# A change to a kernel

A Trainium2 kernel in Tile for eight cores. Each change is traced through the code before it is run; then its result is given, and at the end why.

## The inputs

From the reference program:

~~~python
D_MODEL = 1024
BATCH = 1
SEQ = 128
DEPTH = 1
DEC_BATCH = 1
DEC_SEQ = 2048
PAST_LEN = 256
GRID_W = 64
MIX_WIDTH = D_MODEL
POOL_WINDOWS = (2, 4, 8, 16)
POOL_WIDTH = MIX_WIDTH // 4
POOL_GROUP = POOL_WIDTH // len(POOL_WINDOWS)
ATTN_WIDTH = MIX_WIDTH - POOL_WIDTH
N_HEADS = 6
HEAD_DIM = ATTN_WIDTH // (2 * N_HEADS)
V_DIM = 2 * HEAD_DIM
IN_WIDTH = POOL_WIDTH + 3 * ATTN_WIDTH
N_EXPERTS = 16
CAPACITY_FACTOR = 2
D_EXPERT = D_MODEL
ROPE_BASE = 10000.0
EPS = 1e-6
Q_BLOCK = 128
kernel_name = "hybrid_pool_diffattn_ec_moe_diffusion_step"
_drawn_inputs = setup_float32
def setup_float32(seed: int = 0) -> dict:
    key = jax.random.key(0)
    ks = jax.random.split(key, 32)
    f32 = jnp.float32
    nrm = lambda k, shape, s: jax.random.normal(k, shape, f32) * s
    D = D_MODEL
    return {
        "x_prompt": nrm(ks[0], (BATCH, SEQ, D), 1.0),
        "x_sample": nrm(ks[1], (DEC_BATCH, DEC_SEQ, D), 1.0),
        "cache_k": nrm(ks[2], (DEC_BATCH, DEPTH, PAST_LEN, N_HEADS, 2, HEAD_DIM), 1.0),
        "cache_v": nrm(ks[3], (DEC_BATCH, DEPTH, PAST_LEN, N_HEADS, V_DIM), 1.0),
        "c": nrm(ks[4], (DEC_BATCH, D), 1.0),
        "c_ctx": nrm(ks[5], (D,), 1.0),
        "norm1_g": 1.0 + nrm(ks[6], (DEPTH, D), 0.02),
        "norm2_g": 1.0 + nrm(ks[7], (DEPTH, D), 0.02),
        "w_ada": nrm(ks[8], (DEPTH, D, 6 * D), 0.5 * D ** -0.5),
        "b_ada": nrm(ks[9], (DEPTH, 6 * D), 0.02),
        "w_in": nrm(ks[10], (DEPTH, D, IN_WIDTH), D ** -0.5),
        "q_norm_g": 1.0 + nrm(ks[11], (DEPTH, HEAD_DIM), 0.02),
        "k_norm_g": 1.0 + nrm(ks[12], (DEPTH, HEAD_DIM), 0.02),
        "lambda_q1": nrm(ks[13], (DEPTH, HEAD_DIM), 0.1),
        "lambda_k1": nrm(ks[14], (DEPTH, HEAD_DIM), 0.1),
        "lambda_q2": nrm(ks[15], (DEPTH, HEAD_DIM), 0.1),
        "lambda_k2": nrm(ks[16], (DEPTH, HEAD_DIM), 0.1),
        "subln_g": 1.0 + nrm(ks[17], (DEPTH, V_DIM), 0.02),
        "w_pool": nrm(ks[18], (DEPTH, len(POOL_WINDOWS), POOL_GROUP, POOL_GROUP), POOL_GROUP ** -0.5),
        "pool_scale": 1.0 + nrm(ks[19], (DEPTH, POOL_WIDTH), 0.1),
        "w_out": nrm(ks[20], (DEPTH, MIX_WIDTH, D), MIX_WIDTH ** -0.5),
        "w_router": nrm(ks[21], (DEPTH, D, N_EXPERTS), D ** -0.5),
        "w_gate": nrm(ks[22], (DEPTH, N_EXPERTS, D, D_EXPERT), D ** -0.5),
        "w_up": nrm(ks[23], (DEPTH, N_EXPERTS, D, D_EXPERT), D ** -0.5),
        "w_down": nrm(ks[24], (DEPTH, N_EXPERTS, D_EXPERT, D), D_EXPERT ** -0.5),
    }
def setup_float32(seed=0):
    import zlib
    import numpy as np
    out = dict(_drawn_inputs(seed))
    spreads = {}
    factors = {'cache_k': 6.348,
     'cache_v': 5.296,
     'norm1_g': 2.875,
     'norm2_g': 8.0,
     'q_norm_g': 8.0,
     'k_norm_g': 3.16,
     'lambda_q1': 8.0,
     'lambda_k1': 8.0,
     'lambda_q2': 8.0,
     'lambda_k2': 8.0,
     'subln_g': 8.0,
     'pool_scale': 4.328}
    for name, (base, spread) in spreads.items():
        noise = np.random.default_rng([zlib.crc32(name.encode()), seed]).standard_normal(out[name].shape)
        drawn = base * np.exp(spread * noise) if base else spread * noise
        out[name] = __import__('jax').numpy.asarray(drawn.astype(out[name].dtype))
    for name, factor in factors.items():
        out[name] = (out[name] * factor).astype(out[name].dtype)
    return out
def setup_inputs():
    return {k: jnp.asarray(v).astype(jnp.bfloat16) for k, v in setup_float32(0).items()}
~~~

## The kernel

This version passes the check below. Parts that the changes do not touch are left out, as marked.

~~~python
import math
import numpy as np
import concourse.bass as bass
from concourse import mybir
from concourse.libnrt import ArmIdentity, get_dma_mask_from_physical
from concourse.kernels.custom_comms.mesh import (
    tile_mesh_allgather_device,
    tile_mesh_reducescatter_device,
)
BF = mybir.dt.bfloat16
F16 = mybir.dt.float16
F32 = mybir.dt.float32
I32 = mybir.dt.int32
U32 = mybir.dt.uint32
AF = mybir.ActivationFunctionType
OP = mybir.AluOpType
AX = mybir.AxisListType
ALL8 = [list(range(8))]
CORE = ("core_a", "core_b", "hbm")
EPS = 1e-6
NT = 272
LAM0 = 0.8 - 0.6
def input_shard_spec():
    return {
        "w_ada": (None, None, CORE),
        "b_ada": (None, CORE),
        "w_gate": (None, CORE, None, None),
        "w_up": (None, CORE, None, None),
        "w_down": (None, CORE, None, None),
    }
def _consts():
# ... lines 32 to 63 left out
    def pool_mat(T, w):
        left = w // 2
        right = w - 1 - left
        tt = np.arange(T)
        lo = np.maximum(tt - left, 0)
        hi = np.minimum(tt + right, T - 1) + 1
        m = np.zeros((T, T), np.float32)
        for i in range(T):
            m[i, lo[i] : hi[i]] = 1.0 / (hi[i] - lo[i])
            m[i, i] -= 1.0
        return m
# ... lines 75 to 105 left out
    c["tri"] = (p[:, None] < p[None, :]).astype(np.float16)
    c["iota"] = np.broadcast_to(np.arange(256, dtype=np.float16)[None], (128, 256)).copy()
    tv = np.zeros((128, 17, 3), np.float32)
    for cc in range(16):
# ... lines 110 to 120 left out
def kernel(tc, ins, outs):
    nc = tc.nc
    pid = nc.partition_id()
    V, S, P, G, Y = nc.vector, nc.scalar, nc.tensor, nc.gpsimd, nc.sync
    CN = {k: nc.inline_tensor(v, name="cst_" + k) for k, v in _consts().items()}
    modall = nc.dram_tensor("modall", [8, 2, 768], F32)
    h2all = nc.dram_tensor("h2all", [8 * NT, 1024], BF)
    affall = nc.dram_tensor("affall", [8, 16, NT], F32)
    yds = [nc.dram_tensor("yds%d" % h, [2048, 256], BF) for h in range(4)]
    ydp = [nc.dram_tensor("ydp%d" % h, [128, 256], BF) for h in range(4)]
    def bcast(ap1d, n, parts=128):
        return ap1d.rearrange("(o n) -> o n", o=1).broadcast_to([parts, n])
    S.preload_act_table_set("natural_log_exp_and_others")
    base = tc.alloc_tile_pool(name="base", bufs=1, side="left")
    def cload(name, shape, dt, pool=base, eng=None):
        t = pool.tile(shape, dt, name="t_" + name)
        (eng or Y).dma_start(out=t[:], in_=CN[name][:])
        return t
    kv = tc.alloc_tile_pool(name="kv", bufs=1, side="right")
    ph1 = tc.alloc_tile_pool(name="ph1", bufs=1, side="right")
    wk1 = tc.alloc_tile_pool(name="wk1", bufs=2, side="right")
    px_ = tc.alloc_tile_pool(name="pmix", bufs=1, side="left")
    xkp = tc.alloc_tile_pool(name="xkp", bufs=1, side="left")
    mo1 = tc.alloc_tile_pool(name="modp", bufs=1, side="left")
    cc2 = mo1.tile([128, 2, 8], BF, name="cc2")
    Y.dma_start(out=cc2[:, 0, :], in_=ins["c"][0, :].rearrange("(p j) -> p j", j=8))
    Y.dma_start(out=cc2[:, 1, :], in_=ins["c_ctx"][:].rearrange("(p j) -> p j", j=8))
    wada = mo1.tile([128, 8, 768], BF, name="wada")
# ... lines 149 to 151 left out
    bada = mo1.tile([2, 768], BF, name="bada")
    S.dma_start(out=bada[:], in_=bcast(ins["b_ada"][0, :], 768, 2))
    xt = base.tile([128, 3, 1024], BF, name="xt")
    xs_in = ins["x_sample"][0]
    xp_in = ins["x_prompt"][0]
    cmat = base.tile([128, 3, 128], F16, name="cmat")
    S.dma_start(out=cmat[:], in_=CN["cmat"][:])
    S.dma_start(out=xt[:, 0:2, :], in_=xs_in[bass.ds(pid * 256, 256), :].rearrange("(c p) d -> p c d", p=128))
    S.dma_start(out=xt[0:16, 2, :], in_=xp_in[bass.ds(pid * 16, 16), :])
# ... lines 161 to 168 left out
    rowt = ph1.tile([24, 128], BF, name="rowt")
    G.memset(rowt[:], 0.0)
    S.dma_start(out=rowt[0:8, :], in_=ins["norm1_g"][0, :].rearrange("(j p) -> j p", p=128))
    for k, nme in ((8, "q_norm_g"), (9, "k_norm_g")):
        S.dma_start(out=rowt[k : k + 1, :].rearrange("o (h d) -> o h d", h=2), in_=ins[nme][0:1, :].rearrange("o (h d) -> o h d", h=1).broadcast_to([1, 2, 64]))
    S.dma_start(out=rowt[10:11, :], in_=ins["subln_g"][0:1, :])
    S.dma_start(out=rowt[16:24, :], in_=ins["norm2_g"][0, :].rearrange("(j p) -> j p", p=128))
    S.dma_start(out=rowt[11:13, :], in_=ins["pool_scale"][0, :].rearrange("(j p) -> j p", p=128))
    win = ph1.tile([128, 8, 2560], BF, name="win")
# ... lines 178 to 180 left out
    rope = ph1.tile([128, 2, NT], F32, name="rope")
# ... lines 182 to 185 left out
    KT = kv.tile([128, 8, 12, NT], F16, name="KT")
    KC = kv.tile([128, 12, 256], F16, name="KC")
    VS = kv.tile([128, 8, 2, 6, 130], F16, name="VS")
    VC = kv.tile([128, 2, 6, 130], F16, name="VC")
    VP = kv.tile([128, 6, 130], F16, name="VP")
    QA = kv.tile([128, 12 * NT + 16], F16, name="QA")
    QA3 = QA[:, 0 : 12 * NT].rearrange("p (i t) -> p i t", t=NT)
    mixT = base.tile([128, 8, NT], F16, name="mixT")
    eps = base.tile([128, 1], F32, name="eps")
    V.memset(eps[:], EPS)
    ps = tc.alloc_tile_pool(name="ps1", bufs=2, space=bass.MemoryType.PSUM)
    modr = ph1.tile([16, 768], F32, name="modr")
    with tc.high_priority():
        sc = mo1.tile([128, 2, 8], F16, name="sc")
        se = mo1.tile([128, 2, 8], F32, name="se")
# ... lines 201 to 204 left out
        mrow = mo1.tile([2, 768], F32, name="mrow")
        pm0 = ps.tile([128, 512], F32, name="z", bufs=4)
        pm1 = ps.tile([128, 512], F32, name="ssq")
# ... lines 208 to 214 left out
    ph2 = tc.alloc_tile_pool(name="ph2", bufs=1, side="left")
    ss = base.tile([128, 4], F32, name="ss")
    rstd = base.tile([128, 4], F32, name="rstd")
    NR = (128, 128, 48)
    diags = []
    G.memset(ss[:], 1.0)
    for ch in range(3):
        n = NR[ch]
        jk = wk1.tile([128, 1024], BF, name="jk", bufs=1)
# ... lines 224 to 226 left out
    for ch in range(3):
        n = NR[ch]
        dg = ph1.tile([128, 128], F16, name="dg%d" % ch)
        V.tensor_scalar(dg[:n], ident[:n], rstd[:n, ch : ch + 1], None, OP.mult)
        diags.append(dg)
    xnT = xkp.tile([128, 8, 304], F32, name="xk", tag="xk")
    for j in range(8):
        px = ps.tile([128, 512], F32, name="rot")
# ... lines 235 to 237 left out
        if j % 2:
            S.copy(xnT[:, j, :], px[:, 0:304])
        else:
            V.tensor_copy(xnT[:, j, :], px[:, 0:304])
    prow = ps.tile([128, 1024], BF, name="ssq")
    identb = ph1.tile([128, 128], BF, name="identb")
    G.tensor_copy(identb[:], ident)
    P.transpose(prow[:, 0:24], rowt[:], identb[0:24, 0:24])
    cols = base.tile([128, 24], F32, name="cols")
# ... lines 247 to 251 left out
    pmc = ps.tile([128, 512], F32, name="ssq")
    for i in range(6):
        P.transpose(pmc[:, i * 16 : i * 16 + 16], modr[:, i * 128 : i * 128 + 128], ident32[0:16, 0:16])
    modc = ph1.tile([128, 2, 8, 6], F32, name="modc")
    modf = modc[:].rearrange("p s r i -> p s (r i)")
    s1 = ph1.tile([128, 2, 8], F32, name="s1")
    hT = ph1.tile([128, 8, 304], F16, name="hT")
    with tc.high_priority():
# ... lines 260 to 262 left out
        for j in range(8):
            if j % 2 == 0:
                S.activation(hT[:, j, 0:256], xnT[:, j, 0:256], AF.Identity, scale=s1[:, 0, j : j + 1], bias=modf[:, 0, j : j + 1])
            else:
                V.tensor_scalar(hT[:, j, 0:256], xnT[:, j, 0:256], s1[:, 0, j : j + 1], modf[:, 0, j : j + 1], OP.mult, OP.add)
        for E, a, b, s in ((G, 256, 288, 1), (V, 288, 304, 0)):
# ... lines 269 to 272 left out
    m2c = base.tile([128, 2, 8], F32, name="m2c")
    sh2c = base.tile([128, 2, 8], F32, name="sh2c")
# ... lines 275 to 277 left out
    cosg = ph1.tile([128, 2, NT], F32, name="cosg")
    sinq = ph1.tile([128, NT], F32, name="sinq")
    rotg = ph1.tile([128, 2, 128], F16, name="rotg")
# ... lines 281 to 285 left out
    bands = px_.tile([128, 4, 2, 256], F16, name="bands")
    bandc = px_.tile([48, 4, NT], F16, name="bandc")
    wpb = px_.tile([128, 2, 128], BF, name="wpb")
    pt = px_.tile([128, 3, 256], F16, name="pt")
    ck = ph2.tile([128, 2, 768], BF, name="ck")
    cv = ph2.tile([128, 2, 768], BF, name="cv")
    lamv = ph2.tile([1, 4, 64], BF, name="lamv")
# ... lines 293 to 295 left out
    for r in range(4, 8):
        kz = V.memset(KT[64:128, r : r + 1].rearrange("p r i t -> p (r i t)").bitcast(F32), 0.0)
        tc.add_manual_dep(
# ... lines 299 to 315 left out
    kob = xkp.tile([128, 8, 304], F32, name="kob", tag="xk")
    kown = kob[0:64].rearrange("p a b -> p (a b)").bitcast(F16)[:, 0 : 12 * NT].rearrange("p (i t) -> p i t", t=NT)
    vown = ph2.tile([128, 2, 6, 130], F16, name="vown")
    vpo = ph2.tile([16, 6, 130], F16, name="vpo")
# ... lines 320 to 322 left out
    def cache_k():
        for c in range(2):
            for q in range(2):
                pk = ps.tile([128, 1024], BF, name="z", bufs=4)
                for i in range(6):
                    P.transpose(pk[0:64, i * 128 : i * 128 + 128], ck[:, c, (6 * q + i) * 64 : (6 * q + i) * 64 + 64], identb[:])
                (S.copy if q else V.tensor_copy)(KC[0:64, 6 * q : 6 * q + 6, c * 128 : c * 128 + 128], pk[0:64, 0:768].rearrange("p (i t) -> p i t", i=6))
    st = {}
    def qk_a(m):
        z = ps.tile([128, 512], F32, name="z", bufs=4)
        for j in range(8):
            P.matmul(z[:, 0:NT], win[:, j, 256 + m * 128 : 384 + m * 128], hT[:, j, 0:NT], start=(j == 0), stop=(j == 7))
        sq = wk1.tile([128, NT], F16, name="sq")
        S.activation(sq[:], z[:, 0:NT], AF.Square, scale=1.0 / 16)
        st[m] = (z, sq)
    def qk_b(m):
        z, sq = st[m]
        w = 1 if m >= 6 else 0
        pm = ps.tile([128, 512], F32, name="ssq")
        P.matmul(pm[:, 0:NT], blk4, sq[:], start=True, stop=True)
        rs = wk1.tile([128, NT], F32, name="rs")
        S.activation(rs[:], pm[:, 0:NT], AF.Ln, bias=eps[:])
        S.activation(rs[:], rs[:], AF.Exp, scale=-0.5)
        zn = wk1.tile([128, NT], F16, name="zn")
        V.tensor_tensor(zn[:], z[:, 0:NT], rs[:], OP.mult)
        t1 = wk1.tile([128, NT], F16, name="t1")
        G.tensor_tensor(t1[:], zn[:], cosg[:, w], OP.mult)
        st[m] = (zn, t1)
    def qk_c(m):
        zn, t1 = st.pop(m)
        isk = m >= 6
        h = m % 6
        pr = ps.tile([128, 512], F32, name="rot")
        P.matmul(pr[:, 0:NT], rotg[:, 1 if isk else 0], zn[:], start=True, stop=True)
        t2 = wk1.tile([128, NT], F16, name="t2")
        V.tensor_tensor(t2[:], pr[:, 0:NT], rope[:, 1] if isk else sinq[:], OP.mult)
        dst = kown if isk else QA3
        for n in range(2):
            V.tensor_tensor(dst[0:64, 2 * h + n, :], t1[64 * n : 64 * n + 64], t2[64 * n : 64 * n + 64], OP.add)
    def qk_chunks(ms, after={}):
        k = len(ms)
        for x in range(k + 2):
            if x < k:
                qk_a(ms[x])
            if 1 <= x <= k:
                qk_b(ms[x - 1])
            if x >= 2:
                qk_c(ms[x - 2])
                after.get(ms[x - 2], lambda: None)()
    def v_part(ch):
        n = NR[ch]
        a = ch * 128
        pv = ps.tile([128, 512], F32, name="z", bufs=4)
        for j in range(8):
            P.matmul(pv[:n], hT[:, j, a : a + n], win[:, j, 1792:2304], start=(j == 0), stop=(j == 7))
        pw = ps.tile([128, 512], F32, name="z", bufs=4)
        for j in range(8):
            P.matmul(pw[:n, 0:256], hT[:, j, a : a + n], win[:, j, 2304:2560], start=(j == 0), stop=(j == 7))
        dv = vown[:, ch] if ch < 2 else vpo[:]
        n = 128 if ch < 2 else 16
        S.copy(dv[:, 0:4, 0:128], pv[0:n].rearrange("p (h d) -> p h d", d=128))
        S.copy(dv[:, 4:6, 0:128], pw[0:n, 0:256].rearrange("p (h d) -> p h d", d=128))
    def p_part(ch):
        n = NR[ch]
        a = ch * 128
        pp = ps2.tile([128, 512], F32, name="s2")
        for j in range(8):
            P.matmul(pp[:n, 0:256], hT[:, j, a : a + n], win[:, j, 0:256], start=(j == 0), stop=(j == 7))
        S.copy(pt[:n, ch, :], pp[:n, 0:256])
    VSf = VS[:].rearrange("p r c h d -> p r (c h d)")
    VPf = VP[:].rearrange("p h d -> p (h d)")
    def pass1(h):
        late = None
        for qc in range(2):
            mx = px_.tile([128, 2, 5], F32, name="mx", bufs=3)
            for b in range(5):
                w = 512 if b < 4 else 256
                for n in range(2):
                    i = 2 * h + n
                    s1p = ps2.tile([128, 512], F32, name="s1")
                    rhs = KT[:, 2 * b : 2 * b + 2, i, 0:256] if b < 4 else KC[:, i, :]
                    P.matmul(s1p[:, 0:w], QA3[:, i, qc * 128 : qc * 128 + 128], rhs, start=True, stop=True)
                    V.reduce_max(mx[:, n, b : b + 1], s1p[:, 0:w], AX.X)
# ... lines 406 to 408 left out
            nm = px_.tile([128, 2], F16, name="nm", bufs=3)
            V.tensor_reduce(nm[:], mx[:], AX.X, OP.max, negate=True)
            def late(qc=qc, nm=nm):
                mp = ps2.tile([128, 512], F32, name="s1")
                for n in range(2):
                    P.matmul(mp[64:65, n * 128 : n * 128 + 128], nm[:, n : n + 1], ident, start=True, stop=True, skip_group_check=True)
                V.tensor_copy(QA3[64:65, 2 * h : 2 * h + 2, qc * 128 : qc * 128 + 128], mp[64:65, 0:256].rearrange("p (n q) -> p n q", n=2))
# ... lines 416 to 419 left out
    with tc.collective(replica_groups=ALL8, shared_outs=[KT[0:64], VSf, VPf], sems=4) as cc:
        ik = []
        def send_k(g):
            hs = slice(6 * g, 6 * g + 6)
            ik.append(cc.remote_dma_broadcast_einops(KT[0:64, :, hs], kown[:, hs], remote_sem=cc.sems[g], repeat="R p h t -> S p R h t"))
        iv = []
        def send_v():
            v_part(1)
            iv.append(cc.remote_dma_broadcast_einops(VSf, vown[:].rearrange("p c h d -> p (c h d)"), remote_sem=cc.sems[2], repeat="R p f -> S p R f"))
# ... lines 429 to 432 left out
        ps1 = tc.alloc_tile_pool(name="psA", bufs=1, space=bass.MemoryType.PSUM)
        ps2 = tc.alloc_tile_pool(name="psB", bufs=3, space=bass.MemoryType.PSUM)
        i2 = cc.remote_dma_broadcast_einops(VPf, vpo[:].rearrange("p h d -> p (h d)"), remote_sem=cc.sems[3], repeat="R p f -> S (R p) f")
        for g in range(2):
            cc.wait_inc(cc.sems[g], ik[g], acquire=[KT[0:64, :, 6 * g : 6 * g + 6]])
        p1 = pass1(0)
        for ch in range(3):
# ... lines 440 to 444 left out
        lt = ph2.tile([1, 2, 64], F32, name="lt")
        G.tensor_tensor(lt[:, 0], lamv[:, 0], lamv[:, 1], OP.mult)
        G.tensor_tensor(lt[:, 1], lamv[:, 2], lamv[:, 3], OP.mult)
        le = ph2.tile([1, 2], F32, name="le")
        V.tensor_reduce(le[:], lt[:], AX.X, OP.add)
        S.activation(le[:], le[:], AF.Exp)
        nl1 = ph2.tile([1, 1], F32, name="nl1")
        V.tensor_tensor(nl1[:], le[:, 1:2], le[:, 0:1], OP.subtract)
        V.tensor_scalar(nl1[:], nl1[:], -LAM0, None, OP.add)
        onesr = base.tile([1, 128], F32, name="onesr")
        G.memset(onesr[:], 1.0)
        pnl = ps2.tile([128, 512], F32, name="s2")
        P.matmul(pnl[:, 0:1], onesr[:], nl1[:], start=True, stop=True)
        nlam = base.tile([128, 1], F32, name="nlam")
        V.tensor_copy(nlam[:], pnl[:, 0:1])
        cc.wait_inc(cc.sems[2], iv[0], acquire=[VSf])
        cc.wait_inc(cc.sems[3], i2, acquire=[VPf])
    wk1.release()
    ph1.release()
# ... lines 464 to 476 left out
    identb2 = base.tile([128, 128], BF, name="identb2")
    G.tensor_copy(identb2[:], ident)
    mid = tc.alloc_tile_pool(name="mid", bufs=1, side="left")
    mbs = mid.tile([128, 4, 1024], F32, name="mbs")
    cb = mid.tile([128, 2, 16], F32, name="cb")
    wr2 = mid.tile([128, 2, 8, 16], F32, name="wr2")
    aff = mid.tile([128, 3, 16], F32, name="aff")
    affT = mid.tile([16, NT], F32, name="affT")
    w0 = tc.alloc_tile_pool(name="w0", bufs=1, side="left")
    W = {}
    wsrc = {"g": "w_gate", "u": "w_up", "d": "w_down"}
    def load_w(nm, pool, after=None):
        t = pool.tile([128, 8, 1024], BF, name="w" + nm)
        src = ins[wsrc[nm[0]]][0, int(nm[1])].rearrange("(j p) n -> p j n", p=128)
        for q in range(2):
            d = Y.dma_start(out=t[:, 4 * q : 4 * q + 4], in_=src[:, 4 * q : 4 * q + 4])
            if after is not None:
                sync_after(d, after)
        W[nm] = t
    def sync_after(d, after):
        tc.add_manual_dep(
            d.ins, after.ins.name,
            mybir.DependencyInfo(mybir.DependencyClass.Sync, mybir.DependencyReason.DATA),
            reason="keeps the DMA queues free for the exchange",
        )
    load_w("g0", w0)
    wo = tc.alloc_tile_pool(name="wo", bufs=1, side="left")
    wout = wo.tile([128, 8, 1024], BF, name="wout")
    g2b = wo.tile([128, 1024], BF, name="g2b")
    wrb = wo.tile([128, 8, 16], BF, name="wrb")
    pat = tc.alloc_tile_pool(name="pat", bufs=1, side="left")
    at = tc.alloc_tile_pool(name="att", bufs=3, side="left")
    def extra():
        for gp in range(2):
            pb = ps2.tile([128, 512], F32, name="s1")
# ... lines 512 to 517 left out
            pl = pat.tile([128, NT], F16, name="pl")
            V.tensor_copy(pl[:], pb[:, 0:NT])
            yield
            pq = ps2.tile([128, 512], F32, name="s1")
# ... lines 522 to 524 left out
        kp = pat.tile([64, 12, 128], F16, name="kp")
        G.tensor_copy(kp[:].rearrange("p i (r t) -> p i r t", r=8), KT[0:64, :, :, 256:272].rearrange("p r i t -> p i r t"))
        cko = pat.tile([128, 12, 64], BF, name="cko")
        yield
        for q in range(2):
            pk = ps2.tile([128, 1024], F16, name="s1")
# ... lines 531 to 535 left out
        cvo = pat.tile([128, 6, 128], BF, name="cvo")
        G.tensor_copy(cvo[:], VP[:, :, 0:128])
        Y.dma_start(out=outs[3][0, 0], in_=cvo[:])
        psc4 = ps2.tile([128, 512], F32, name="s1")
# ... lines 540 to 543 left out
        pmx = pat.tile([128, 3], F32, name="pmx")
        V.tensor_reduce(pmx[:], sc3, AX.X, OP.max, negate=True)
        yield
        pe = pat.tile([128, 3, 128], F32, name="pe")
        psm = pat.tile([128, 3], F32, name="psm")
# ... lines 549 to 552 left out
        lsel = pat.tile([128, 1], F32, name="lsel")
        V.scalar_tensor_tensor(lsel[:], nlam[:], pmk[:, 0:1], pmk[:, 1:2], OP.mult, OP.add)
        V.tensor_scalar(psm[:], psm[:], lsel[:], None, OP.mult)
        pa = pat.tile([128, 3, 128], F16, name="pa")
# ... lines 557 to 560 left out
        ppt = ps2.tile([128, 1024], F16, name="s1")
        for b in range(3):
            P.transpose(ppt[:, b * 128 : b * 128 + 128], pa[:, b], ident)
        paT = pat.tile([128, 3, 128], F16, name="paT")
# ... lines 565 to 567 left out
        pov = ps2.tile([128, 512], F32, name="s1")
# ... lines 569 to 573 left out
        pon = pat.tile([128, 2, 128], F16, name="pon")
        pov_s = pat.tile([128, 2, 128], F32, name="pov_s")
        pos_ = pat.tile([128, 2], F32, name="pos_")
        poj = pat.tile([128, 128], F32, name="poj")
# ... lines 578 to 586 left out
        pot = ps2.tile([128, 1024], F16, name="s1")
# ... lines 588 to 591 left out
    O = {}
    pts = {}
    def scores(g):
        h, kc = g // 18, g % 18
        s2 = ps2.tile([128, 512], F32, name="s2")
        for n in range(2):
            i = 2 * h + n
            hf = (kc % 2) * 128
            lh = KT[:, kc // 2, i, hf : hf + 128] if kc < 16 else KC[:, i, hf : hf + 128]
            P.matmul(s2[:, n * 256 : n * 256 + 256], lh, QA3[:, i, 0:256], start=True, stop=True)
        pt2 = at.tile([128, 512], F16, name="pt2")
        S.activation(pt2[:], s2[:], AF.Exp)
        pts[g] = pt2
    def values(g):
        h, kc = g // 18, g % 18
        if kc == 0:
            O[h] = [ps1.tile([128, 512], F32, name="o%d" % n) for n in range(2)]
        pt2 = pts.pop(g)
        vv = VS[:, kc // 2, kc % 2, h, 0:129] if kc < 16 else VC[:, kc % 2, h, 0:129]
        for n in range(2):
            for qc in range(2):
                P.matmul(O[h][n][:, qc * 129 : qc * 129 + 129], pt2[:, n * 256 + qc * 128 : n * 256 + qc * 128 + 128], vv, start=(kc == 0 and qc == 0), stop=(kc == 17), skip_group_check=True)
    def finish(h):
        Oh = O.pop(h)
        osb = at.tile([128, 2, 258], F32, name="osb", bufs=2)
        S.copy(osb[:, 0], Oh[0][:, 0:258])
        V.tensor_copy(osb[:, 1], Oh[1][:, 0:258])
        rc = at.tile([128, 2, 2], F32, name="rc")
        V.reciprocal(rc[:], osb[:].rearrange("p n (q d) -> p n q d", d=129)[:, :, :, 128])
        V.tensor_scalar(rc[:, 1, :], rc[:, 1, :], nlam[:], None, OP.mult)
        oc = at.tile([128, 2, 128], F32, name="oc")
        os_ = at.tile([128, 2], F32, name="os")
        oj = at.tile([128, 128], F32, name="oj")
# ... lines 625 to 630 left out
        on = at.tile([128, 2, 128], F16, name="on")
# ... lines 632 to 634 left out
    def finish_t(h, on):
        tp = ps2.tile([128, 1024], F16, name="s2")
        for qc in range(2):
            P.transpose(tp[:, qc * 128 : qc * 128 + 128], on[:, qc], ident)
        V.tensor_scalar(mixT[:, 2 + h, 0:256], tp[:, 0:256], slg, 1.0 - LAM0, OP.mult, OP.mult)
# ... lines 640 to 643 left out
    def load_mod(t, s, pn):
        f = t[:].rearrange("p a b -> p (a b)")
        Y.dma_start(out=f[:, 0:256], in_=bcast(modall[2, s, 512:768], 256, pn))
        Y.dma_start(
            out=f[:, 256:4096].rearrange("p (r f) -> p r f", r=5),
            in_=modall[3:8, s, :].rearrange("(o r) f -> o r f", o=1).broadcast_to([pn, 5, 768]),
        )
    load_mod(mbs, 0, 128)
    def between(h):
        if h == 1:
            zt = mid.tile([128, 512], BF, name="zt")
# ... lines 655 to 662 left out
        if h == 1:
# ... lines 664 to 666 left out
            wrf = at.tile([128, 8, 16], F32, name="wrf", bufs=1)
            G.tensor_copy(wrf[:], wrb[:])
            crow = at.tile([1, 2, 16], F32, name="crow", bufs=1)
            for s in range(2):
                pc = ps2.tile([128, 512], F32, name="s1")
# ... lines 672 to 674 left out
            pc = ps2.tile([128, 512], F32, name="s1")
            P.matmul(pc[:, 0:32], onesr[:], crow[:].rearrange("p s e -> p (s e)"), start=True, stop=True)
            V.tensor_copy(cb[:].rearrange("p s e -> p (s e)"), pc[:, 0:32])
    NEXT = (1, 1, 1, 1, 1, 2, 1, 2, 1, 2, 1, 2, 1, 2, 1, 1, 1, 1)
    nxt = iter(())
    done = None
    for g in range(110):
        if g < 108:
            if g % 18 == 0:
                for _ in nxt:
                    pass
                nxt = pass1(g // 18 + 1) if g < 90 else iter(())
            scores(g)
            for _ in range(NEXT[g % 18]):
# ... lines 689 to 700 left out
    for ch in range(2):
        for hf in range(2):
            po[ch, hf] = ps2.tile([128, 512], F32, name="s2" if (ch, hf) == (1, 1) else "s1")
    def proj(j):
        for ch in range(2):
            for hf in range(2):
                P.matmul(po[ch, hf][:], mixT[:, j, ch * 128 : ch * 128 + 128], wout[:, j, hf * 512 : hf * 512 + 512], start=(j == 0), stop=(j == 7))
# ... lines 708 to 715 left out
    x1p = tc.alloc_tile_pool(name="x1p", bufs=1, side="right")
    mbg = x1p.tile([16, 1024], F32, name="mbg")
    Y.dma_start(out=mbg[:, 0:256], in_=bcast(modall[6, 1, 512:768], 256, 16))
    Y.dma_start(out=mbg[:, 256:1024], in_=bcast(modall[7, 1, :], 768, 16))
    w1 = tc.alloc_tile_pool(name="w1", bufs=1, side="right")
    op = tc.alloc_tile_pool(name="outp", bufs=2, side="left")
    mbp = op.tile([16, 3, 1024], F32, name="mbp", bufs=1)
# ... lines 723 to 736 left out
    def oa(ch):
        n = NR2[ch]
        a = ch * 128
        mb = mbs if ch < 2 else mbp
        if ch == 2:
            for hf in range(2):
                po[2, hf] = ps.tile([128, 512], F32, name="po2")
                for j in range(8):
                    P.matmul(po[2, hf][:n], mixT[:, j, a : a + n], wout[:, j, hf * 512 : hf * 512 + 512], start=(j == 0), stop=(j == 7))
        x1 = op.tile([128, 1024], F32, name="x1", bufs=3)
        for hf in range(2):
            cs = slice(hf * 512, hf * 512 + 512)
            V.tensor_tensor(x1[:n, cs], po[ch, hf][:n], mb[:n, 0, cs], OP.mult)
            (G if hf else V).tensor_tensor(x1[:n, cs], x1[:n, cs], xt[:n, ch, cs], OP.add)
        s2s = op.tile([128, 1], F32, name="s2s", bufs=3)
        h2b = x1p.tile([128, 1024], BF, name="h2b", bufs=3)
# ... lines 753 to 756 left out
    def ob(ch):
        n = NR2[ch]
        a = ch * 128
        sp = 0 if ch < 2 else 1
        x1, s2s, h2b = X1[ch]
        x1T = op.tile([128, 8, 128], F32, name="x1T")
        for q in range(2):
            tp = ps.tile([128, 4, 128], F32, name="tp", bufs=1 + 1)
# ... lines 765 to 767 left out
            if q:
                S.copy(x1T[:, 4 * q : 4 * q + 4, 0:n], tp[:, :, 0:n])
            else:
                V.tensor_copy(x1T[:, 4 * q : 4 * q + 4, 0:n], tp[:, :, 0:n])
        lg = ps.tile([128, 512], F32, name="lg")
        for j in range(8):
            P.matmul(lg[:n, 0:16], x1T[:, j, 0:n], wr2[:, sp, j, :], start=(j == 0), stop=(j == 7))
        l2 = op.tile([128, 16], F32, name="l2")
        V.scalar_tensor_tensor(l2[:n], lg[:n, 0:16], s2s[:n], cb[:n, sp, :], OP.mult, OP.add)
        nm2 = op.tile([128, 1], F32, name="nm2")
        V.tensor_reduce(nm2[:n], l2[:n], AX.X, OP.max, negate=True)
        sm2 = op.tile([128, 1], F32, name="sm2")
# ... lines 780 to 782 left out
        tq = ps.tile([128, 512], F32, name="lg")
        P.transpose(tq[0:16, 0:n], aff[:n, ch, :], ident32[:n, :n])
        V.tensor_copy(affT[:, a : a + n], tq[0:16, 0:n])
    def oc_(ch):
        n = NR2[ch]
        a = ch * 128
        x1, s2s, h2b = X1[ch]
        mb = mbs if ch < 2 else mbp
        tm = op.tile([128, 1024], F32, name="tm", bufs=1)
        for hf in range(2):
            cs = slice(hf * 512, hf * 512 + 512)
            V.scalar_tensor_tensor(tm[:n, cs], x1[:n, cs], s2s[:n], mb[:n, 2, cs], OP.mult, OP.mult)
            (V if hf else G).tensor_tensor(h2b[:n, cs], tm[:n, cs], mb[:n, 1, cs], OP.add)
        return h2b
    def od(ch):
        n = NR2[ch]
        a = ch * 128
        x1, s2s, h2b = X1[ch]
        x1b = op.tile([128, 1024], BF, name="x1b")
        S.copy(x1b[:n], x1[:n])
        for q in range(4):
            yo = yds[q][bass.ds(pid * 256 + a, n), :] if ch < 2 else ydp[q][bass.ds(pid * 16, 16), :]
            S.dma_start(out=yo, in_=x1b[:n, q * 256 : q * 256 + 256])
    with tc.collective(replica_groups=ALL8, shared_outs=[h2v[0], affall[:]], sems=2) as cc:
        oa(0)
        oa(1)
        ps2.release()
        ps1.release()
        ps = tc.alloc_tile_pool(name="ps3", bufs=2, space=bass.MemoryType.PSUM)
        ob(0)
        i0 = cc.remote_dma_broadcast_einops(h2v[0], oc_(0)[:], remote_sem=cc.sems[0], repeat="R p d -> S (R p) d")
        oa(2)
        ob(1)
        ob(2)
        i4 = cc.remote_dma_broadcast_einops(affall[:], affT[:], remote_sem=cc.sems[1], repeat="R e t -> S R e t")
        hb1 = oc_(1)
        hb2 = oc_(2)
        for ch in range(3):
            od(ch)
        cc.wait_inc(cc.sems[1], i4, acquire=[affall[:]])
        cc.wait_inc(cc.sems[0], i0, acquire=[h2v[0]])
    op.release()
    wo.release()
    sl = tc.alloc_tile_pool(name="sel", bufs=1, side="left")
    bc = sl.tile([128, 8, 256], F32, name="bc")
    bp = sl.tile([2, 8, 16], F32, name="bp")
    for e in range(2):
        row = affall[:, bass.ds(pid * 2 + e, 1), :]
        bcd = (Y if e else S).dma_start(out=bc[64 * e : 64 * e + 64], in_=row[:, :, 0:256].rearrange("r o t -> o r t").broadcast_to([64, 8, 256]))
    bpd = Y.dma_start(out=bp[:], in_=affall[:, bass.ds(pid * 2, 2), 256:272].rearrange("r e t -> e r t"))
    with tc.collective(replica_groups=ALL8, shared_outs=[h2v[1], h2v[2]], sems=2) as cc:
        i1 = cc.remote_dma_broadcast_einops(h2v[1], hb1[:], remote_sem=cc.sems[0], repeat="R p d -> S (R p) d")
        sync_after(cc.last_trigger, bpd)
        i2 = cc.remote_dma_broadcast_einops(h2v[2], hb2[:16], remote_sem=cc.sems[1], repeat="R p d -> S (R p) d")
        cc.wait_inc(cc.sems[0], i1, acquire=[h2v[1]])
        cc.wait_inc(cc.sems[1], i2, acquire=[h2v[2]])
    ps.release()
    ps = tc.alloc_tile_pool(name="ps4", bufs=1, space=bass.MemoryType.PSUM)
    cand, sel2, sel2f, tri, iot, tok = scst
    blk1 = scst2
    ones = sl.tile([128, 128], F16, name="ones")
    V.memset(ones[:], 1.0)
    thr = sl.tile([128, 1], I32, name="thr")
    bas = sl.tile([128, 1], I32, name="bas")
    V.memset(bas[:], 0)
    msk = sl.tile([128, 2048], F16, name="msk")
    SPL = 1088
    cnt = sl.tile([128, 1], F32, name="cnt")
    gef = sl.tile([128, 1], F16, name="gef")
    stp = sl.tile([128, 1], I32, name="stp")
    bcf = bc[:].rearrange("p r t -> p (r t)")
    pg = ps.tile([128, 512], F32, name="pgate")
    cn2 = sl.tile([128, 1], F32, name="cn2")
    nxt = sl.tile([128, 1], I32, name="nxt")
    V.tensor_tensor(thr[:], bas[:], cand[:, 0:1], OP.bitwise_or)
    for it, sft in enumerate((24, 18, 12, 6, 0)):
        V.tensor_scalar(msk[:, 0:SPL], bcf[:, 0:SPL], thr[:].bitcast(F32), None, OP.is_ge)
        S.activation(msk[:, 0:SPL], msk[:, 0:SPL], AF.Identity, accum_out=cn2[:])
        V.tensor_scalar(msk[:, SPL:], bcf[:, SPL:], thr[:].bitcast(F32), 0.0, OP.is_ge, OP.add, accum_out=cnt[:])
        if it < 4:
            V.tensor_tensor(nxt[:], bas[:], cand[:, it + 1 : it + 2], OP.bitwise_or)
        gi = V.tensor_scalar(gef[:], cnt[:], cn2[:], 255.5, OP.add, OP.is_ge)
        pn = ps.tile([128, 512], F32, name="pn")
        P.matmul(pn[:, 0:1], blk1[:], gef[:], start=True, stop=True)
        V.tensor_scalar(stp[:], pn[:, 0:1], -1.0, float(1 << sft), OP.add, OP.mult)
        if it < 4:
            V.tensor_tensor(thr[:], nxt[:], stp[:], OP.bitwise_or)
        V.tensor_tensor(bas[:], bas[:], stp[:], OP.bitwise_or)
        for c in range(4 * it, min(4 * it + 4, 17)):
            if c < 16:
                mm = P.matmul(pg[:, 2 * c : 2 * c + 2], bcf[:, c * 128 : c * 128 + 128], sel2f[:], start=True, stop=True)
            else:
                mm = P.matmul(pg[:, 32:34], bp[:].rearrange("p r t -> p (r t)"), ident32[0:2, 0:2], start=True, stop=True)
            sync_after(mm, gi)
    atk = sl.tile([128, 2, 17], F32, name="atk")
    S.copy(atk[:].rearrange("p e c -> p c e"), pg[:, 0:34].rearrange("p (c e) -> p c e", e=2))
    V.tensor_scalar(msk[:], bcf, bas[:].bitcast(F32), None, OP.is_ge)
    bpf = bp[:].rearrange("p r t -> p (r t)")
    m8 = sl.tile([2, 16], F32, name="m8")
    rep = sl.tile([2, 128], F32, name="rep")
    V.max(m8[:, 0:8], bpf)
    V.match_replace(rep[:], m8[:, 0:8], bpf, -1.0)
    V.max(m8[:, 8:16], rep[:])
    mkp = sl.tile([2, 128], F16, name="mkp")
    V.tensor_scalar(mkp[:], bpf, m8[:, 15:16], None, OP.is_ge)
    pm = ps.tile([128, 512], F32, name="pm")
    for c in range(16):
        P.matmul(pm[:, 2 * c : 2 * c + 2], msk[:, c * 128 : c * 128 + 128], sel2[:], start=True, stop=True)
    P.matmul(pm[:, 32:34], mkp[:], ident[0:2, 0:2], start=True, stop=True)
    mt = sl.tile([128, 2, 17], F16, name="mt")
    V.tensor_copy(mt[:].rearrange("p e c -> p c e"), pm[:, 0:34].rearrange("p (c e) -> p c e", e=2))
    mtf = mt[:].rearrange("p e c -> p (e c)")
    pp1 = ps.tile([128, 512], F32, name="pp1")
    P.matmul(pp1[:, 0:34], tri[:], mtf, start=True, stop=True)
    pp2 = ps.tile([128, 512], F32, name="pp2")
    P.matmul(pp2[:, 0:34], ones[:], mtf, start=True, stop=True)
    tot = sl.tile([128, 2, 17], F32, name="tot")
    V.tensor_copy(tot[:].rearrange("p e c -> p (e c)"), pp2[:, 0:34])
    cum = sl.tile([128, 2, 17], F32, name="cum")
    on1 = sl.tile([128, 17], F32, name="on1")
    V.memset(on1[:], 1.0)
    V.memset(cum[:], 0.0)
    for e in range(2):
        V.tensor_tensor_scan(cum[:, e, 0:16], on1[:, 0:16], tot[:, e, 0:16], 0.0, OP.mult, OP.add)
    V.tensor_tensor(cum[:, :, 0:16], cum[:, :, 0:16], tot[:, :, 0:16], OP.subtract)
    pos = sl.tile([128, 2, 17], F32, name="pos")
    posf = pos[:].rearrange("p e c -> p (e c)")
    V.scalar_tensor_tensor(posf, pp1[:, 0:34], 1.0, cum[:].rearrange("p e c -> p (e c)"), OP.add, OP.add)
    V.tensor_tensor(posf, posf, mtf, OP.mult)
    V.tensor_scalar(posf, posf, -1.0, None, OP.add)
    vals = sl.tile([128, 2, 17, 5], BF, name="vals")
    glo = sl.tile([128, 2, 17], F32, name="glo")
    for e in range(2):
        G.tensor_copy(vals[:, e, :, 0:3], tok[:].rearrange("p (c k) -> p c k", k=3))
    G.tensor_copy(vals[:, :, :, 3], atk[:])
    G.tensor_tensor(glo[:], atk[:], vals[:, :, :, 3], OP.subtract)
    G.tensor_copy(vals[:, :, :, 4], glo[:])
    gidx = sl.tile([128, 6], I32, name="gidx")
    yidx = sl.tile([128, 6], I32, name="yidx")
    gat = sl.tile([128, 6], F32, name="gat")
    gtm = sl.tile([128, 6, 5], F32, name="gtm")
    G.memset(gtm[:], 0.0)
    CK = [((3 * e, 128, 0), (3 * e + 1, 128, 128), (3 * e + 2, 16, 256)) for e in range(2)]
    xgs = {}
    for e in range(2):
        pr = ps.tile([128, 512], F32, name="pr%d" % e)
        for c in range(17):
            ns = 256 if c < 16 else 16
            o1 = sl.tile([128, 256], F16, name="o1", bufs=3)
            V.tensor_scalar(o1[:, 0:ns], iot[:, 0:ns], pos[:, e, c : c + 1], None, OP.is_equal)
            if c < 16:
                for hf in range(2):
                    P.matmul(pr[:, 5 * hf : 5 * hf + 5], o1[:, hf * 128 : hf * 128 + 128], vals[:, e, c, :], start=(c == 0 and hf == 0), stop=(c == 15), skip_group_check=True)
            else:
                P.matmul(pr[0:16, 10:15], o1[:, 0:16], vals[:, e, c, :], start=False, stop=True, skip_group_check=True)
        k = slice(3 * e, 3 * e + 3)
        V.tensor_copy(gtm[:, 3 * e : 3 * e + 2, :], pr[:, 0:10].rearrange("p (k f) -> p k f", f=5))
        V.tensor_copy(gtm[0:16, 3 * e + 2, :], pr[0:16, 10:15])
        V.scalar_tensor_tensor(gidx[:, k], gtm[:, k, 1], 16.0, gtm[:, k, 0], OP.mult, OP.add)
        V.scalar_tensor_tensor(yidx[:, k], gtm[:, k, 2], 16.0, gtm[:, k, 0], OP.mult, OP.add)
        V.tensor_tensor(gat[:, k], gtm[:, k, 3], gtm[:, k, 4], OP.add)
        for kk, n, a in CK[e]:
            xg = sl.tile([128, 1024], BF, name="xg", bufs=5)
            xgs[kk] = xg
            gd = G.indirect_dma_start(
                out=xg[:n], out_offset=None, in_=h2all[:, :],
                in_offset=bass.IndirectOffsetOnAxis(ap=gidx[:n, kk : kk + 1].bitcast(U32), axis=0),
            )
    ps.release()
    for nm in ("g1", "u1", "d1"):
        load_w(nm, w1, after=gd)
    ex = tc.alloc_tile_pool(name="ex", bufs=2, side="left")
    psx = tc.alloc_tile_pool(name="ps5", bufs=2, space=bass.MemoryType.PSUM)
    hids = []
    xeTs = []
    def turn(e):
        xeT = ex.tile([128, 8, NT], BF, name="xeT")
        xeTs.append(xeT)
        for k, n, a in CK[e]:
            xg = xgs[k]
            for q in range(2):
                tp = psx.tile([128, 4, 256], BF, name="tp")
                for kk in range(4):
                    j = 4 * q + kk
                    P.transpose(tp[:, kk, 0:n], xg[:n, j * 128 : j * 128 + 128], identb2[:n, :n])
                V.tensor_copy(xeT[:, 4 * q : 4 * q + 4, a : a + n], tp[:, :, 0:n])
    def hidden(e):
        xeT = xeTs[e]
        hid = ex.tile([128, 8, NT], BF, name="hid")
        hids.append(hid)
        for f in range(8):
            pg = psx.tile([128, 512], F32, name="pg")
            pu = psx.tile([128, 512], F32, name="pu")
            for wt, t in ((W["g%d" % e], pg), (W["u%d" % e], pu)):
                for j in range(8):
                    P.matmul(t[:, 0:NT], wt[:, j, f * 128 : f * 128 + 128], xeT[:, j, :], start=(j == 0), stop=(j == 7))
            sg = ex.tile([128, NT], F32, name="sg")
            S.activation(sg[:], pg[:, 0:NT], AF.Silu)
            V.tensor_tensor(hid[:, f, :], sg[:], pu[:, 0:NT], OP.mult)
    last = {}
    def down(e, q0, nq):
        w = 256 * nq
        cs = slice(q0 * 256, q0 * 256 + w)
        for k, n, a in CK[e][::-1]:
            yb = ex.tile([128, 512], BF, name="yb", bufs=3)
            gb = mbs[:, 3] if n == 128 else mbg[:]
            py = psx.tile([128, 512], F32, name="py")
            for f in range(8):
                P.matmul(py[:n, 0:w], hids[e][:, f, a : a + n], W["d%d" % e][:, f, cs], start=(f == 0), stop=(f == 7))
            V.scalar_tensor_tensor(yb[:n, 0:w], py[:n, 0:w], gat[:n, k : k + 1], gb[:n, cs], OP.mult, OP.mult)
            for q in range(q0, q0 + nq):
                sd = G.indirect_dma_start(
                    out=(yds if n == 128 else ydp)[q][:, :], out_offset=bass.IndirectOffsetOnAxis(ap=yidx[:n, k : k + 1].bitcast(U32), axis=0),
                    in_=yb[:n, (q - q0) * 256 : (q - q0) * 256 + 256], in_offset=None, compute_op=OP.add,
                )
                last[q, k] = sd
                if n == 128:
                    if k % 3 == 0:
                        tc.declare_no_dep(sd.ins, last[q, k + 1].ins, reason="an expert's slots name distinct rows")
                    if e == 1:
                        for k0 in (0, 1):
                            sync_after(sd, last[q, k0])
    turn(0)
    hidden(0)
    turn(1)
    down(0, 0, 2)
    down(0, 2, 2)
    hidden(1)
    def halves(t, n):
        f = t[:].rearrange("p a b -> p (a b)")
        return [f[:, i * 4096 : i * 4096 + 4096].rearrange("p (r f) -> p r f", r=8) for i in range(n)]
    rcv = halves(w0.tile([128, 8, 1024], BF, name="wg0"), 2) + halves(w1.tile([128, 8, 1024], BF, name="wu0"), 2)
    rcp = ex.tile([128, 1024], BF, name="rcp", bufs=1)
    fall = halves(w1.tile([128, 8, 1024], BF, name="wg1"), 2) + halves(w1.tile([128, 8, 1024], BF, name="wu1"), 2)
    falp = ex.tile([128, 1024], BF, name="falp", bufs=1)
    fo = ex.tile([128, 4, 512], BF, name="fo", bufs=1)
    fp = ex.tile([16, 1024], BF, name="fp", bufs=1)
    incs = {}
    def cq(q, n=1):
        return slice(q * 256, q * 256 + 256 * n)
    def a2a(cc, q, sem):
        i0 = cc.remote_dma_broadcast_einops(rcv[q], yds[q][:].rearrange("(q two) d -> q (two d)", two=2), remote_sem=sem, rearrange="R (S p) f -> S p R f")
        for k0 in (3, 4):
            sync_after(cc.last_trigger, last[q, k0])
        i1 = cc.remote_dma_broadcast_einops(rcp[:, cq(q)], ydp[q][:], remote_sem=sem, rearrange="R (S p) f -> S (R p) f")
        incs[q] = i0 + i1
    def fold(q):
        pa_ = psx.tile([128, 512], F32, name="pu" if q % 2 else "pg")
        for R in range(8):
            P.matmul(pa_[:], identb2[:], rcv[q][:, R, :], start=(R == 0), stop=(R == 7))
        V.tensor_copy(fo[:, q, 0:256], pa_[:, 0:256])
        S.copy(fo[:, q, 256:512], pa_[:, 256:512])
        pc_ = psx.tile([128, 512], F32, name="py")
        P.matmul(pc_[0:16, 0:256], fsel[:], rcp[:, cq(q)], start=True, stop=True)
        V.tensor_copy(fp[:, cq(q)], pc_[0:16, 0:256])
    ident_of = [ArmIdentity(k, n=512) for k in range(512)]
    def send0(cc, q, sem):
        for arm in tc.SwitchCoreId([mybir.EngineType.Pool], n=512):
            r = arm.logical % 8
            chip = int(arm) - int(arm) % 8
            peers = [ident_of[chip + k] for k in range(8)]
            root = [k for k in peers if k.logical % 8 == 0][0]
            masks = [get_dma_mask_from_physical(int(k) % 128, int(root) % 128) for k in peers]
            m = masks[int(arm) % 8]
            kw = dict(remote_sem=sem, pid=root.pa.pnc, routing_id=root.pa.rid, dma_engine_mask=m)
            cc.remote_dma(fall[q][:, r, :], fo[:, q, :], **kw)
            if q == 3:
                cc.remote_dma(falp[16 * r : 16 * r + 16, :], fp[:], **kw)
            if r == 0:
                cc.wait_inc(sem, (1 + (q == 3)) * sum(bin(x).count("1") for x in masks), acquire=[fall[q]] + ([falp[:]] if q == 3 else []))
    def store(q):
        with tc.If(pid == 0):
            for two in range(2):
                Y.dma_start(
                    out=outs[1][0].rearrange("(r p two) d -> two p r d", r=8, two=2)[two][:, :, cq(q)],
                    in_=fall[q][:, :, two * 256 : two * 256 + 256],
                )
            if q == 3:
                Y.dma_start(out=outs[0][0], in_=falp[:])
    with tc.collective(replica_groups=ALL8, shared_outs=rcv + [rcp[:], falp[:]] + fall, sems=8) as cc:
        def fold_send(q):
            cc.wait_inc(cc.sems[q], incs[q], acquire=[rcv[q], rcp[:, cq(q)]])
            fold(q)
            send0(cc, q, cc.sems[4 + q])
            store(q)
        for q in range(4):
            down(1, q, 1)
            if q:
                a2a(cc, q - 1, cc.sems[q - 1])
        fold_send(0)
        a2a(cc, 3, cc.sems[3])
        for q in range(1, 4):
            fold_send(q)
    psx.release()
    ex.release()
    sl.release()
    w0.release()
    mid.release()
    px_.release()
    base.release()
    w1.release()
    x1p.release()
~~~

## The check

Each version is built for the chip and then run in the instruction-level simulator with its race detector on. The run must end, and the outputs must be finite and agree with the reference within bounds. A version can fail by a data race, a semaphore race, a deadlock, NaN or inf, wrong values, a read of memory that it has not written, or a refusal by the build. The simulator fills memory that was never written with NaN and refuses most reads of bytes that still belong to an earlier tile. Tile gives a tile its slot at its first write; tiles of one tag take their slots in the order in which the code first writes them, while other ready work may be reordered; a deadlock over slots is found when the kernel is built. The race detector takes semaphore waits and drains, with what follows from them, as order. Queue order serves between TensorE's matmuls and transposes, except in the row-tile case below; on another engine it does not order a compute instruction's write after an earlier compute instruction's read, whatever the distance. It also counts as data races, when nothing orders them, two engines on one PSUM bank and 32-partition quadrant, reads included; two matmuls from different row tiles of one tiling mode into one bank and quadrant; and two Pool instructions in which different Q7 cores both read or both write the same 16 partitions, the cores being counted from each operand's start partition. A wait on an engine's compute instruction covers its earlier compute instructions. Most reads of SBUF or PSUM bytes last written under another tensor's name are refused, padding included.

## Change 1, to the kernel above

~~~diff
--- before.py
+++ after.py
@@ -1005,8 +1005,6 @@
     turn(0)
     hidden(0)
     turn(1)
-    down(0, 0, 2)
-    down(0, 2, 2)
     hidden(1)
     def halves(t, n):
         f = t[:].rearrange("p a b -> p (a b)")
@@ -1015,8 +1013,6 @@
     rcp = ex.tile([128, 1024], BF, name="rcp", bufs=1)
     fall = halves(w1.tile([128, 8, 1024], BF, name="wg1"), 2) + halves(w1.tile([128, 8, 1024], BF, name="wu1"), 2)
     falp = ex.tile([128, 1024], BF, name="falp", bufs=1)
-    fo = ex.tile([128, 4, 512], BF, name="fo", bufs=1)
-    fp = ex.tile([16, 1024], BF, name="fp", bufs=1)
     incs = {}
     def cq(q, n=1):
         return slice(q * 256, q * 256 + 256 * n)
@@ -1030,11 +1026,11 @@
         pa_ = psx.tile([128, 512], F32, name="pu" if q % 2 else "pg")
         for R in range(8):
             P.matmul(pa_[:], identb2[:], rcv[q][:, R, :], start=(R == 0), stop=(R == 7))
-        V.tensor_copy(fo[:, q, 0:256], pa_[:, 0:256])
-        S.copy(fo[:, q, 256:512], pa_[:, 256:512])
+        V.tensor_copy(fall[q][:, 0, 0:256], pa_[:, 0:256])
+        S.copy(fall[q][:, 0, 256:512], pa_[:, 256:512])
         pc_ = psx.tile([128, 512], F32, name="py")
         P.matmul(pc_[0:16, 0:256], fsel[:], rcp[:, cq(q)], start=True, stop=True)
-        V.tensor_copy(fp[:, cq(q)], pc_[0:16, 0:256])
+        V.tensor_copy(falp[0:16, cq(q)], pc_[0:16, 0:256])
     ident_of = [ArmIdentity(k, n=512) for k in range(512)]
     def send0(cc, q, sem):
         for arm in tc.SwitchCoreId([mybir.EngineType.Pool], n=512):
@@ -1045,11 +1041,12 @@
             masks = [get_dma_mask_from_physical(int(k) % 128, int(root) % 128) for k in peers]
             m = masks[int(arm) % 8]
             kw = dict(remote_sem=sem, pid=root.pa.pnc, routing_id=root.pa.rid, dma_engine_mask=m)
-            cc.remote_dma(fall[q][:, r, :], fo[:, q, :], **kw)
-            if q == 3:
-                cc.remote_dma(falp[16 * r : 16 * r + 16, :], fp[:], **kw)
-            if r == 0:
-                cc.wait_inc(sem, (1 + (q == 3)) * sum(bin(x).count("1") for x in masks), acquire=[fall[q]] + ([falp[:]] if q == 3 else []))
+            if r:
+                cc.remote_dma(fall[q][:, r, :], fall[q][:, 0, :], **kw)
+                if q == 3:
+                    cc.remote_dma(falp[16 * r : 16 * r + 16, :], falp[0:16, :], **kw)
+            else:
+                cc.wait_inc(sem, (1 + (q == 3)) * sum(bin(x).count("1") for x in masks[1:]), acquire=[fall[q]] + ([falp[:]] if q == 3 else []))
     def store(q):
         with tc.If(pid == 0):
             for two in range(2):
@@ -1066,10 +1063,12 @@
             send0(cc, q, cc.sems[4 + q])
             store(q)
         for q in range(4):
-            down(1, q, 1)
+            if q == 3:
+                fold_send(0)
+            down(0, q, 1)
             if q:
                 a2a(cc, q - 1, cc.sems[q - 1])
-        fold_send(0)
+            down(1, q, 1)
         a2a(cc, 3, cc.sems[3])
         for q in range(1, 4):
             fold_send(q)
~~~

### Trace

1. The diff, hunk by hunk.
   - Hunk 1 removes `down(0, 0, 2)` and `down(0, 2, 2)` ahead of `hidden(1)`.
   - Hunk 2 drops the tiles `fo` and `fp` from pool `ex`.
   - Hunk 3 makes `fold` write `fall[q][:, 0, 0:256]` (VectorE), `fall[q][:, 0, 256:512]` (ScalarE) and `falp[0:16, cq(q)]` (VectorE).
   - Hunk 4 makes only arms with `r` nonzero send, from slot 0 of their own `fall[q]` and from `falp[0:16]`; arms with `r == 0` wait for the sum over `masks[1:]`.
   - Hunk 5 puts `down(0, q, 1)` and `down(1, q, 1)` in the q loop, with `a2a(q-1)` between them and `fold_send(0)` at the head of trip 3.

2. Hunk 1: are `down(0)`'s operands still alive after `hidden(1)`? It reads `hids[0]`, `W["d0"]`, `gat`, `yidx`, `mbs` and `mbg`. `hid` and `xeT` are tags of `ex`, whose `bufs=2`; there are exactly two of each, so the second `hid` takes the other slot. `W["d0"]` has the tag `wd0`; the reused tags are `wg0`, `wu0`, `wg1` and `wu1`. No printed line reuses `wd0`, although its load is in left-out lines. `yb` is a fresh tile per call with three slots, freed by its own DMA. `mbs` and `mbg` are released at the end. The operands stand.

3. Hunk 5, the order written out.
   - q=0: `down(0,0)`, `down(1,0)`.
   - q=1: `down(0,1)`, `a2a(0)`, `down(1,1)`.
   - q=2: `down(0,2)`, `a2a(1)`, `down(1,2)`.
   - q=3: `fold_send(0)`, `down(0,3)`, `a2a(2)`, `down(1,3)`.
   - After: `a2a(3)`, `fold_send(1..3)`.

   Does `a2a(q)` ever start before expert 1 has added into `yds[q]`? `a2a(0)` is written after `down(1,0)`, which sets `last[0,3]` and `last[0,4]`, and `sync_after(cc.last_trigger, last[q, k0])` finds both. For q=2, `a2a(2)` follows `down(1,2)` of the previous trip. For q=3 it follows the loop. No key is missing.

4. Do the two experts' accumulates into one quarter now collide? The Trainium skill's DMA page says an accumulate reads its destination and writes it later, so an intervening write is lost, and the earlier DMA's semaphore must be waited for. Now `down(0,q)` and `down(1,q)` are nearly adjacent. For e=0 the k order is 2, 1, 0; at k=0 `declare_no_dep` names `last[q,1]`, the same expert's distinct rows. For e=1 each 128-row DMA carries `sync_after(sd, last[q, k0])` for `k0` 0 and 1, both set in the same trip. At k=3 the released edge is to `last[q,4]` only. The 16-row pair k=2 and k=5 on `ydp[q]` has no released edge, so Tile's tracked dependency keeps it. Column use with `nq=1` is `yb[:n, 0:256]`, written by `scalar_tensor_tensor` with w=256. The accumulates are ordered.

5. Hunk 3 legality and banks. `fall[q]` is a bf16 SBUF view of 8 × 512 columns; `fall[q][:, 0, 0:256]` is [128,256], matching `pa_[:, 0:256]`. `falp[0:16, cq(q)]` is [16,256], matching `pc_[0:16, 0:256]`. Both engines read one PSUM bank of `pa_`, as halves of one tile; Tile's bank tracking serialises two engines on a bank. SBUF outputs in bf16 are legal. The dropped tiles only free space.

6. Who owns the bytes of `fall` when `fold(0)` first writes them? `fall[0]` and `fall[1]` are the new tile `wg1`, `fall[2]` and `fall[3]` the new `wu1`. The old tiles were read by `hidden(1)`, which is issued before the collective lists `fall` in `shared_outs`, and Tile orders the new first write behind those readers. Peers write slots 1..7 of core 0's `fall`, covered by the collective's entry. On core 0 the local writers touch slot 0 only. Row r of `[:, r, :]` is 512 elements, 1024 bytes, so slot 0 ends where slot 1 begins: no byte is shared. For `falp`, rows 0..15 are local and peers write `16*r` upward from 16. Disjoint also.

7. Does the source of a send get overwritten? On core r, `fall[q][:, 0, :]` is written by `fold(q)` once and read by `cc.remote_dma`. Nobody sends into `fall` or `falp` of a non-root core: every `cc.remote_dma` has `pid=root.pa.pnc`. `falp[0:16]` is filled at q=0..3 in four 256-column pieces and sent only at q=3, after the fourth piece, by tile dependency. `falp[0:16]` is therefore fully written. Each send follows its VectorE and ScalarE writes, which Tile tracks.

8. Core 0's reads. `store(q)` reads all eight slots. Slot 0 comes from the local copies; slots 1..7 are acquired by `wait_inc(..., acquire=[fall[q]] ...)`. The acquire covers the whole view, slot 0 included, so it depends on the local copies as well, and the store itself reads them. With the self-send gone, no write of slot 0 is missing: `fold` runs on every core. For q=3, `falp` rows 0..15 are the local ones and 16..127 the peers'. A builder objection to local writes of a `shared_outs` view before its acquire would be unseen behaviour; no printed line shows one.

9. The count in the wait. Formerly the sum ran over all eight masks; now over `masks[1:]`, with q=3 doubled for two sends. Senders are arms with `r = arm.logical % 8` nonzero; masks are indexed by `int(arm) % 8`. Is index 0 the arm left out? `root = [k for k in peers if k.logical % 8 == 0][0]` does not promise that the root is `peers[0]`. Where it is, the seven remaining masks are exactly the seven senders'. Where it is not, the sum is still right if the root's mask and `masks[0]` have the same number of bits; otherwise the wait would be short or would never be met. Neither `ArmIdentity` nor the mask function is printed, so this stays an open risk rather than a finding.

10. Hunk 5 and a cycle between cores. `fold_send(0)` in trip 3 waits on `sems[0]`, fed by all cores' `a2a(0)`, which is issued in trip 1 on every core and depends only on `down(1,0)` and earlier. Core 0 then waits on `sems[4]` for seven peers, each of which needs only the same `a2a(0)` data and its own `fold(0)`. `down(0,3)` and `a2a(2)` queue behind on Pool, but nothing waited for earlier needs them. `a2a(1)` has also been issued already. `sems[0..3]` and `sems[4..7]` are each used once. No cycle follows.

11. PSUM slots in trip 3: `fold(0)` uses one `pg` and one `py`, `down` uses `py`, each with two slots and each tile freed by its reader. The matmuls of `fold(0)` wait for `sems[0]`, so TensorE may stall in front of `down(0,3)`, which costs time only. A later `py` user waits on copies that depend on nothing later. The stall resolves.

12. Weighing. The riskiest new access is the local write of `fall[q][:, 0, :]` inside a buffer that peers write; it is closed by sends to `fall[q][:, r, :]` under `if r:`, which leave slot 0 to the local copies. The remaining doubt is `masks[1:]` against a root that is not index 0, together with builder rules on shared outputs. Should that doubt come true, a hang or a short wait is met first. The forecast is a pass.

Verdict before the run: it passes the check (chance of passing: 72 in 100).

### Result

The version deadlocked.

~~~text
concourse.bass_interp.DeadlockException: Deadlock detected!
 Core 0 deadlocked waiting for Sem106 (collective_5_88), sem=96 is_ge 104 in instruction I-18041
 Core 0 deadlocked waiting for Sem96 (barrier_Pool_Activation_PE_DVE_SP_gather), sem=3 is_ge 4 in instruction I-15009
~~~

## Trying a fix

Step 9 named it. Core 0's Sem106 stops at 96; the wait that counts `masks[1:]` asks for 104. So index 0 is a sender, and root's own, larger mask is counted in its place. The sum must take the same `k.logical % 8` test as the sends.

~~~diff
--- before.py
+++ after.py
@@ -1047,5 +1047,5 @@
                     cc.remote_dma(falp[16 * r : 16 * r + 16, :], falp[0:16, :], **kw)
             else:
-                cc.wait_inc(sem, (1 + (q == 3)) * sum(bin(x).count("1") for x in masks[1:]), acquire=[fall[q]] + ([falp[:]] if q == 3 else []))
+                cc.wait_inc(sem, (1 + (q == 3)) * sum(bin(x).count("1") for k, x in zip(peers, masks) if k.logical % 8), acquire=[fall[q]] + ([falp[:]] if q == 3 else []))
     def store(q):
         with tc.If(pid == 0):
~~~

Each counted mask now belongs to an arm that takes the `if r:` branch, so the announced total equals the increments that arrive, wherever the root sits among `peers`. Totals may differ between chips, but the join pads them. No space or transfer is added. What remains is a fault that the deadlock hid: the local writes of slot 0 inside a shared output, or the reordered accumulates. Both looked ordered in the trace, so a pass is likely. Chance of passing: 80 in 100.

The patched version passed the check.

The pass confirms that the sum over the arms with nonzero `k.logical % 8` is what the seven senders deliver; the patched version was not run on a chip. The patch cures the fault, adds no order and gives up no part of the change. The wait's count stands only in this line, so no other place needs mending. The new order of the calls and the local writes of slot 0 passed together, untested apart.

## Why change 1 failed

The rule comes from the code: the term left out of an expected count must be the one that belongs to the core that does not send. Here `r` is logical while `masks[int(arm) % 8]` is physical. Before the change all eight arms sent and all eight masks were summed, so the numbering could not matter. A chip with the same core numbering would wait for ever too (not run).

The trace in hindsight. Step 9 asked the right question and named both outcomes, "the wait would be short or would never be met", then left it as "an open risk rather than a finding"; step 12 then forecast a pass. A pass needed index 0 to be the root, or the root's mask and `masks[0]` to have equally many bits, and the trace showed neither.

The printed code gave reason for doubt. `root = [k for k in peers if k.logical % 8 == 0][0]` searches for the root, which would be needless if it were always `peers[0]`. Each mask is computed from its own pair of physical cores, and the bits are counted mask by mask, so equal widths could not be assumed.

Step 10 also erred: it let core 0 wait on `sems[4]` as an instruction with work queueing "behind on Pool". The wait is only declared, and what waits is the later access of the acquired buffers. Step 10's "No cycle follows" does not exclude a hang, since no cycle is needed when a count is never delivered.

To carry over. When a change removes one sender from a counted exchange, check that the term removed from the expected count is selected by the same key, logical or physical, as the sender, and treat per-peer counts as unequal unless the code shows otherwise.
